# A change to a kernel

A Trainium2 kernel in raw Bass. Each change is traced through the code before it is run; then its result is given, and at the end why.

## The inputs

From the reference program:

~~~python
D_MODEL = 1024
BATCH = 1
SEQ = 256
DEPTH = 1
DEC_BATCH = 1
DEC_SEQ = 1024
PAST_LEN = 512
GRID_W = 64
HEAD_DIM = 128
N_HEADS = D_MODEL // HEAD_DIM
N_KV_HEADS = N_HEADS // 4
Q_BLOCK = 128
ROPE_THETA = 10000.0
ATTN_W = N_HEADS * HEAD_DIM
KV_W = N_KV_HEADS * HEAD_DIM
POOL_WINDOWS = (2, 4, 8, 16)
POOL_GROUPS = len(POOL_WINDOWS)
POOL_W = D_MODEL // 2
POOL_GC = POOL_W // POOL_GROUPS
IN_W = ATTN_W + 2 * KV_W + POOL_W + 2 * D_MODEL
N_EXP_GROUPS = 4
EXP_PER_GROUP = 4
N_EXPERTS = N_EXP_GROUPS * EXP_PER_GROUP
TOP_K = 2
D_EXPERT = 256
EPS = 1e-6
kernel_name = "hybrid_diffusion_prefix_gqa_pool_hiermoe_step"
_drawn_inputs = setup_inputs
def setup_inputs(seed: int = 0) -> dict:
    key = jax.random.key(seed)
    ks = jax.random.split(key, 26)
    f32 = jnp.float32
    nrm = lambda k, shape, s: jax.random.normal(k, shape, f32) * s
    return {
        'x_prompt': nrm(ks[0], (BATCH, SEQ, D_MODEL), 1.0),
        'x_sample': nrm(ks[1], (DEC_BATCH, DEC_SEQ, D_MODEL), 1.0),
        'cache_k': nrm(ks[2], (DEC_BATCH, DEPTH, PAST_LEN, N_KV_HEADS, HEAD_DIM), 1.0),
        'cache_v': nrm(ks[3], (DEC_BATCH, DEPTH, PAST_LEN, N_KV_HEADS, HEAD_DIM), 1.0),
        'c': nrm(ks[4], (DEC_BATCH, D_MODEL), 1.0),
        'c_ctx': nrm(ks[5], (D_MODEL,), 1.0),
        'norm1_g': 1.0 + nrm(ks[6], (DEPTH, D_MODEL), 0.02),
        'norm2_g': 1.0 + nrm(ks[7], (DEPTH, D_MODEL), 0.02),
        'w_ada': nrm(ks[8], (DEPTH, D_MODEL, 6 * D_MODEL), 0.5 * D_MODEL ** -0.5),
        'b_ada': nrm(ks[9], (DEPTH, 6 * D_MODEL), 0.02),
        'w_in': nrm(ks[10], (DEPTH, D_MODEL, IN_W), D_MODEL ** -0.5),
        'q_norm_g': 1.0 + nrm(ks[11], (DEPTH, HEAD_DIM), 0.02),
        'k_norm_g': 1.0 + nrm(ks[12], (DEPTH, HEAD_DIM), 0.02),
        'w_pool': nrm(ks[13], (DEPTH, POOL_GROUPS, POOL_GC, POOL_GC), POOL_GC ** -0.5),
        'pool_scale': 1.0 + nrm(ks[14], (DEPTH, POOL_W), 0.02),
        'w_branch_a': nrm(ks[15], (DEPTH, ATTN_W, D_MODEL), ATTN_W ** -0.5),
        'w_branch_b': nrm(ks[16], (DEPTH, POOL_W, D_MODEL), POOL_W ** -0.5),
        'w_out': nrm(ks[17], (DEPTH, D_MODEL, D_MODEL), D_MODEL ** -0.5),
        'w_router_group': nrm(ks[18], (DEPTH, D_MODEL, N_EXP_GROUPS), D_MODEL ** -0.5),
        'w_router_expert': nrm(ks[19], (DEPTH, D_MODEL, N_EXPERTS), D_MODEL ** -0.5),
        'w_exp_gate': nrm(ks[20], (DEPTH, N_EXPERTS, D_MODEL, D_EXPERT), D_MODEL ** -0.5),
        'w_exp_up': nrm(ks[21], (DEPTH, N_EXPERTS, D_MODEL, D_EXPERT), D_MODEL ** -0.5),
        'w_exp_down': nrm(ks[22], (DEPTH, N_EXPERTS, D_EXPERT, D_MODEL), D_EXPERT ** -0.5),
        'final_norm_g': 1.0 + nrm(ks[23], (D_MODEL,), 0.02),
    }
def setup_inputs(seed=0):
    import zlib
    import numpy as np
    out = dict(_drawn_inputs(seed))
    spreads = {}
    factors = {'cache_k': 8.0,
     'cache_v': 8.0,
     'norm1_g': 2.887,
     'norm2_g': 5.567,
     'q_norm_g': 8.0,
     'k_norm_g': 3.092,
     'pool_scale': 8.0,
     'final_norm_g': 2.902}
    for name, (base, spread) in spreads.items():
        noise = np.random.default_rng([zlib.crc32(name.encode()), seed]).standard_normal(out[name].shape)
        drawn = base * np.exp(spread * noise) if base else spread * noise
        out[name] = __import__('jax').numpy.asarray(drawn.astype(out[name].dtype))
    for name, factor in factors.items():
        out[name] = (out[name] * factor).astype(out[name].dtype)
    return out
~~~

## The kernel

This version passes the check below. Parts that the changes do not touch are left out, as marked.

~~~python
from collections import namedtuple
from contextlib import ExitStack
import numpy as np
import concourse.bass as bass
from concourse import mybir
ALU = mybir.AluOpType
ACT = mybir.ActivationFunctionType
AX = mybir.AxisListType
F32 = mybir.dt.float32
F32R = mybir.dt.float32r
I32 = mybir.dt.int32
P = 128
D = 1024
CTX, LAT, PAST = 256, 1024, 512
TOK = CTX + LAT
TILES = TOK // P
CTX_TILES = CTX // P
KC = D // P
HEADS, KV, HD = 8, 2, 128
GRP = HEADS // KV
# ... lines 21 to 23 left out
EG, EPG, NE, FE = 4, 4, 16, 256
NR = EG + NE
EPS = 1e-6
# ... lines 27 to 43 left out
class Tally:
    def __init__(self, eng, sem):
        self.eng, self.sem, self.n, self.extra = eng, sem, 0, 0
    def step(self, ins):
        ins.then_inc(self.sem, 1)
        self.n += 1
        self.eng.wait_ge(self.sem, self.extra + self.n)
    def enter(self, i, per):
        self.start, self.per, self.extra = self.n, per, i * per
# ... lines 53 to 55 left out
def build(nc, io, last_block=99):
    with ExitStack() as ctx:
        base = (nc.sbuf_base + 31) // 32 * 32
        def at(name, shape, dt, off):
            return nc.alloc_sbuf_tensor_at(name, shape, dt, offset=base + off)
# ... lines 61 to 65 left out
        KB = 1024
        RA, RHL, RKV, RW, RS, RC = 0, 40 * KB, 120 * KB, 176 * KB, 200 * KB, 205 * KB
        psum = ctx.enter_context(nc.psum_tensor("psum", [P, 4096], F32))
        small_at = [RC]
        def small(name, shape):
            n = 4 * int(np.prod(shape[1:]))
# ... lines 72 to 78 stand in the diff
        mods = small("mods", [P, 48, 2])
# ... lines 80 to 86 stand in the diff
        nsq = small("nsq", [P, TILES])
        ntmp = small("ntmp", [P, TILES])
        rmax = small("rmax", [P, 4])
        nmax = small("nmax", [P, 2, GRP])
        esum = small("esum", [P, 2, GRP])
        gate1 = small("gate1", [P, 4])
        einv = small("einv", [P, 2, GRP])
        short_max_, short_nmax, short_sum, short_inv = (small(n, [P, GRP]) for n in ("short_max", "short_nmax", "short_sum", "short_inv"))
# ... lines 95 to 97 left out
        xnT = at("xnT", [P, KC, TOK], F32, RKV)
        ada = [at(f"ada{j}", [P, KC, PAIR], F32, RKV + (40 + 8 * j) * KB) for j in range(2)]
# ... lines 100 to 114 left out
        dpool = at("dpool", [P, 4, TOK], F32, RKV)
        qT = at("qT", [P, HEADS, TOK], F32, RA)
        cos = at("cos", [P, LAT], F32, RKV + 28 * KB)
        sin = at("sin", [P, LAT], F32, RKV + 32 * KB)
# ... lines 119 to 124 stand in the diff
        kraw = [stage, at("kraw1", [P, TOK], F32, RKV + 40 * KB)]
        vraw = [stage, at("vraw1", [P, TOK], F32, RKV + 45 * KB)]
        kc_raw = at("kc_raw", [P, KV, PAST], F32, RKV + 50 * KB)
        gate_raw = at("gate_raw", [P, TOK], F32, RKV + 50 * KB)
        gst_late = [at(f"gst_late{j}", [P, TOK], F32, RW + (11 + 5 * j) * KB) for j in range(2)]
        sq_hi = at("sq_hi", [P, GRP, P], F32R, RW)
        sq_lo = at("sq_lo", [P, GRP, P], F32R, RW + 2 * KB)
        sprob = at("sprob", [P, GRP, CTX], F32, RW + 4 * KB)
        sprobT = [[at(f"sprobT{b}_{c}", [P, GRP * P], F32, (RS if b == 0 else RKV + 45 * KB) + 2 * c * KB) for c in range(2)] for b in range(2)]
# ... lines 134 to 141 stand in the diff
        ada_first = [sem(f"ada_first{b}") for b in range(8)]
        XP_PAIRS, GATE_PAIRS, Q_PAIRS = 2, 7, 4
        G0, Q0, K0, V0, L0 = 2, 9, 13, 14, 15
        N_PAIRS = 16
        def pass_wait(pool):
            pool.sem_inc(passed, 1)
        par_sets = (0, 1536)
        AUX = (3072, 3584)
        ROWS_AT = AUX[0]
        SCALE = HD ** -0.5
        SHORTS = 4
        SHORT_PV = 1024
        def turned_at(z, c):
# ... lines 155 to 160 stand in the diff
                    psum[:, par_sets[1] + 512 * (n % 3):par_sets[1] + 512 * (n % 3) + w].rearrange("p (t d) -> p t d", d=P))
        with nc.Block() as block:
            @block.sync
            def _(sp):
                sp.dma_start(cc[:], io["cvec"]).then_inc(s["c_in"], 16)
                for t in range(TILES):
# ... lines 167 to 169 left out
                    if t == 1:
                        sp.dma_start(vecs[:], io["vecs"]).then_inc(s["consts"], 16)
# ... lines 172 to 177 left out
                def load_w(n):
                    sp.wait_ge(s["w_lo1"], n)
                    sp.dma_start(w_raw[:], io["w_in"][bass.ds(n, 1)].rearrange("o p k n -> p (o k) n")).then_inc(s["w_in0"], 16)
                def load_ada(n, j):
# ... lines 182 to 185 left out
                    sp.dma_start(ada[j][:], io["w_ada"][bass.ds(2 * n + j, 1)].rearrange("o p k n -> p (o k) n")).then_inc(s[f"ada_in{j}"], 16)
# ... lines 187 to 191 left out
                for c in range(4):
                    if c:
                        sp.wait_ge(s["xp_used"], c)
                    sp.dma_start(icnt[:], io["icnt"][c:c + 1, :].broadcast_to([P, TOK])).then_inc(s["icnt_in"], 16)
# ... lines 196 to 199 left out
                def store_gate(i, j):
                    sp.wait_ge(s[f"gate_r{j}"], i + 1)
                    sp.dma_start(io["gates"][bass.ds(2 * i + j, 1)].rearrange("o p n -> p (o n)"), gst[j][:]).then_inc(s[f"gate_st{j}"], 16)
# ... lines 203 to 208 left out
                load_w(Q0)
                store_gate(GATE_PAIRS - 1, 0)
                store_gate(GATE_PAIRS - 1, 1)
                for c in range(4):
                    sp.wait_ge(s["py_out"], 3 * (c + 1))
                    sp.dma_start(io["poolT"][c], sq[c % 2][:]).then_inc(s["py_st"], 16)
                    sp.wait_ge(s["py_st"], 16 * (c + 1))
                    if c == 0:
                        sp.wait_ge(s["d_done"], 4)
                        sp.dma_start(cos[:], io["cos"]).then_inc(s["rope"], 16)
                        sp.dma_start(sin[:], io["sin"]).then_inc(s["rope"], 16)
                with sp.Fori(0, Q_PAIRS) as i:
# ... lines 221 to 229 stand in the diff
                sp.dma_start(io["out_v"][0], vraw[0][:, 0:CTX]).then_inc(s["vout0"], 16)
                sp.wait_ge(s["k_lo"], 2)
                sp.wait_ge(s["kout1"], 16)
                sp.dma_start(vals[:, TILES:KEY_TILES, :], io["cache_v"]).then_inc(s["cache_in"], 16)
                sp.wait_ge(s["v_raw"], 2)
                sp.dma_start(io["out_v"][1], vraw[1][:, 0:CTX]).then_inc(s["vout1"], 16)
# ... lines 236 to 239 left out
                sp.wait_ge(s["cache_in"], 16)
            @block.tensor
            def _(pe):
# ... lines 243 to 281 left out
                def project(n, j, hooks={}):
                    pe.wait_ge(s[f"w_hi{j}"], n + 1)
                    pe.wait_ge(s[f"w_lo{j}"], n + 1)
                    pe.wait_ge(s[f"ps_free{j}"], n)
                    for k in range(KC):
                        mm = project_k(j, k)
                        if k in hooks:
                            hooks[k]()
                    mm.then_inc(s[f"mm{j}"], 1)
# ... lines 291 to 329 left out
                with pe.Fori(0, GATE_PAIRS) as i:
                    for j in range(2):
                        project(i + G0, j, hooks={4: lambda: ada_block(i + 5, j), 7: lambda: ada_turn(i + 5, j)})
                pe.wait_ge(s["wpool_in"], 16)
                pe.wait_ge(s["d_done"], 4)
                pe.wait_ge(s["mods_b"], 1)
                def pooled(c):
                    for q, (g, w) in enumerate(GROUPS):
                        n = 3 * c + q
                        if n >= 2:
                            pe.wait_ge(s["py_out"], n - 1)
                        pe.matmul(psum[:, AUX[n % 2]:AUX[n % 2] + w], wpool[:, c, :], dpool[:, c, g:g + w],
                                  start=True, stop=True).then_inc(s["py_ps"], 1)
                project(Q0, 0, hooks={2 * c: lambda c=c: pooled(c) for c in range(4)})
                pe.wait_ge(s["py_out"], 12)
# ... lines 345 to 356 stand in the diff
                    mm.then_inc(s["rs_mm"], 1)
# ... lines 358 to 365 stand in the diff
                    j, (g, w) = n // 3, GROUPS[n % 3]
                    pe.wait_ge(s["v_raw"], 2)
                    if n >= 3:
                        pe.wait_ge(s["v_out_d" if n % 2 == 0 else "v_out_a"], (n - 1) // 2)
                    o = par_sets[1] + 512 * (n % 3)
                    for r in range(w // P):
                        mm = pe.transpose(psum[:, o + r * P:o + (r + 1) * P], vraw[j][:, g + r * P:g + (r + 1) * P], ident[:])
                    mm.then_inc(s["v_ps"], 1)
                def short_score(z):
                    pe.wait_ge(s["s_q"], 2 * z + 2)
                    if z:
# ... lines 377 to 383 stand in the diff
                        pe.matmul(o, sq_hi[:, g, :], kT_hi[:, kv, 0:CTX], start=True, stop=False)
                        pe.matmul(o, sq_hi[:, g, :], kT_lo[:, kv, 0:CTX], start=False, stop=False)
                        mm = pe.matmul(o, sq_lo[:, g, :], kT_hi[:, kv, 0:CTX], start=False, stop=True)
                    mm.then_inc(s["s_scored"], 1)
                def short_turn(z):
                    pe.wait_ge(s["s_normed"], z + 1)
                    if z == 0:
                        pe.wait_ge(s["v_out_a"], 3)
                        pe.wait_ge(s["v_out_d"], 3)
# ... lines 393 to 421 left out
            def _(act):
# ... lines 423 to 452 left out
                for n in range(XP_PAIRS):
                    for j in range(2):
# ... lines 455 to 457 left out
                        if n:
                            act.wait_ge(s["d_done"], j + 1)
# ... lines 460 to 463 left out
                        act.sem_inc(s[f"ps_free{j}"], 1)
                with act.Fori(0, GATE_PAIRS) as i:
                    for j in range(2):
                        act.wait_ge(s[f"mm{j}"], i + G0 + 1)
                        act.wait_ge(s[f"gate_st{j}"], 16 * i)
                        nc.scalar.activation(gst[j][:], psum[:, par_sets[j]:par_sets[j] + TOK], ACT.Sigmoid).then_inc(s[f"gate_r{j}"], 1)
                        act.wait_ge(s[f"gate_r{j}"], i + 1)
                        act.sem_inc(s[f"ps_free{j}"], 1)
                        split(i + G0 + 1, j)
                for c in range(4):
                    for q, (g, w) in enumerate(GROUPS):
                        n = 3 * c + q
                        act.wait_ge(s["py_ps"], n + 1)
                        if c >= 2:
                            act.wait_ge(s["py_st"], 16 * (c - 1))
                        nc.scalar.mul(sq[c % 2][:, g:g + w], psum[:, AUX[n % 2]:AUX[n % 2] + w],
                                      vecs[:, 66 + c:67 + c]).then_inc(s["py_out"], 1)
                def square(n, j):
                    act.wait_ge(s[f"mm{j}"], n + Q0 + 1)
                    if j == 0:
                        act.wait_ge(s["ss_mm"], 2 * n)
# ... lines 485 to 497 stand in the diff
                with act.Fori(0, Q_PAIRS) as i:
# ... lines 499 to 505 stand in the diff
                    root(4, j)
                def k_high(j):
                    act.wait_ge(s["k_fin"], j + 1)
                    nc.scalar.copy(kT_hi[:, j, 0:TOK], kraw[j][:]).then_inc(s["k_hi"], 1)
                def v_rows(j):
                    act.wait_ge(s[f"mm{j}"], V0 + 1)
                    act.wait_ge(s["k_lo"], j + 1)
                    act.wait_ge(s[f"kout{j}"], 16)
                    act.wait_ge(s["ss_mm"], 2 * Q_PAIRS + 1 + j)
                    nc.scalar.copy(vraw[j][:], psum[:, par_sets[j]:par_sets[j] + TOK]).then_inc(s["v_raw"], 1)
                    act.wait_ge(s["v_raw"], j + 1)
                    act.sem_inc(s[f"ps_free{j}"], 1)
                def v_out(n):
                    act.wait_ge(s["v_ps"], n + 1)
                    nc.scalar.copy(*v_chunk(n)).then_inc(s["v_out_a"], 1)
                def short_exp(z):
                    act.wait_ge(s["s_neg_max"], z + 1)
# ... lines 523 to 529 stand in the diff
                        act.wait_ge(s["v_ps"], 3 * z + 3)
                        act.wait_ge(s[f"vout{z}"], 16)
                    else:
                        act.wait_ge(s["s_pv"], z - 1)
                    nc.scalar.copy(sprobT[z % 2][0][:], psum[:, turned_at(z, 0):turned_at(z, 0) + 512]).then_inc(s["s_out_a"], 1)
                def short_values(z):
                    act.wait_ge(s["s_pv"], z + 1)
                    nc.scalar.copy(qT[:, z // 2 * GRP:(z // 2 + 1) * GRP, z % 2 * P:(z % 2 + 1) * P],
# ... lines 538 to 542 left out
                act.wait_ge(s["ck_in"], 16)
                nc.scalar.copy(kT_hi[:, :, TOK:KEYS], kc_raw[:]).then_inc(s["cache_hi"], 1)
                v_rows(1)
                split(L0, 1)
                act.wait_ge(s["q_fin"], HEADS)
                act.wait_ge(s["k_fin"], 2)
# ... lines 549 to 555 left out
                act.wait_ge(s["cache_lo"], 1)
# ... lines 557 to 567 left out
            def _(pool):
# ... lines 569 to 584 left out
                        nc.gpsimd.tensor_tensor(q_lat, q_lat, cos[:], ALU.mult).then_inc(s["q_cos"], 1)
                for j in range(2):
# ... lines 587 to 590 left out
                    nc.gpsimd.tensor_tensor(kraw[j][:, CTX:TOK], kraw[j][:, CTX:TOK], cos[:], ALU.mult).then_inc(s["q_cos"], 1)
                for j in range(2):
                    pool.wait_ge(s["k_hi"], j + 1)
                    nc.gpsimd.tensor_tensor(kT_lo[:, j, 0:TOK], kraw[j][:], kT_hi[:, j, 0:TOK], ALU.subtract).then_inc(s["k_lo"], 1)
                split(L0, 1)
                def short_split(z):
# ... lines 597 to 599 left out
                    else:
                        pool.wait_ge(s["w_lo1"], N_PAIRS)
                        pool.wait_ge(s["q_fin"], HEADS)
# ... lines 603 to 605 left out
                for z in range(SHORTS):
                    short_split(z)
                    if z == 0:
                        pool.wait_ge(s["cache_hi"], 1)
                        nc.gpsimd.tensor_tensor(kT_lo[:, :, TOK:KEYS], kc_raw[:], kT_hi[:, :, TOK:KEYS], ALU.subtract).then_inc(s["cache_lo"], 1)
            @block.vector
            def _(dve):
                own = Tally(dve, s["dve_c"])
                def inverse(r, a, t):
                    own.step(nc.vector.reciprocal(r, r))
                    own.step(nc.vector.tensor_tensor(t, r, r, ALU.mult))
                    own.step(nc.vector.tensor_tensor(t, t, a, ALU.mult))
# ... lines 618 to 624 stand in the diff
                own.step(nc.vector.tensor_tensor(cs[:], cs[:], cc[:], ALU.mult))
                own.step(nc.vector.memset(cs32[:], 0.0))
                own.step(nc.vector.tensor_copy(cs32[:, :, 0:2], cs[:]))
                dve.wait_ge(s["consts"], 32)
                own.step(nc.vector.reduce_sum(sel[:], ident[:].rearrange("p (j r) -> p r j", r=QUAD), AX.X))
                dve.sem_inc(s["c_silu"], 1)
# ... lines 631 to 645 left out
                def first_mods(i):
# ... lines 647 to 649 left out
                    dve.sem_inc(s["fa_mods"], 1)
# ... lines 651 to 707 left out
                for c in range(4):
# ... lines 709 to 725 left out
                    dve.sem_inc(s["xp_used"], 1)
# ... lines 727 to 729 left out
                    dve.sem_inc(s["d_done"], 1)
# ... lines 731 to 733 left out
                with dve.Fori(0, GATE_PAIRS) as i:
                    own.enter(i, 2)
                    for j in range(2):
                        loop_rows(i + 5, j)
                        loop_mods(i + 5, j)
# ... lines 739 to 783 stand in the diff
                    nc.vector.tensor_tensor(sprob[:], sprob[:], short_inv[:].unsqueeze(2).broadcast_to([P, GRP, CTX]), ALU.mult).then_inc(s["s_normed"], 1)
                def short_turned(z):
                    dve.wait_ge(s["s_turned"], 2 * z + 2)
                    if z < 2:
                        dve.wait_ge(s["v_ps"], 3 * z + 3)
# ... lines 789 to 792 left out
                def v_out(n):
                    dve.wait_ge(s["v_ps"], n + 1)
                    nc.vector.tensor_copy(*v_chunk(n)).then_inc(s["v_out_d"], 1)
                dve.wait_ge(s["q_fin"], HEADS)
                dve.wait_ge(s["k_lo"], 2)
# ... lines 798 to 840 left out
        ones_r = at("ones_r", [P, P], F32R, RS + 1792)
# ... lines 842 to 864 left out
        v_hi = at("v_hi", [P, KEY_TILES, KV * HD], F32R, RKV + 42 * KB)
        v_lo = at("v_lo", [P, KEY_TILES, KV * HD], F32R, RKV + 28 * KB)
        inv_row = at("inv_row", [P, GRP, P], F32, RW + 21 * KB)
        TP, PV, SPREAD = 2048, 3584, 1536
        for n in ("q_hi_r q_lo_r scored neg_max exped turned0 turned1 turned2 t_hi0 t_hi1 t_hi2 t_lo0 t_lo1 t_lo2 "
                  "pv_unit pv_out dve_c fill zero v_hi v_lo inv spread row").split():
            s["a_" + n] = sem("b2_" + n)
        for n in "gate0 gate1 st".split():
            s["c_" + n] = sem("b2_late_" + n)
# ... lines 874 to 879 stand in the diff
        def banks_scored(x, g):
            return 12 * x.u + 3 * g
        def chunks(x, g):
            return range(3 * g, 3 * g + 3)
        def over_units(eng, prologue, step, epilogue, own=None, per=0, merge_weights=lambda: None):
            prologue()
            for kv in range(KV):
                with eng.Fori(0, 3) as i:
                    if own:
                        own.enter(i, per)
                    for r in (1, 2):
                        w, x, n = (latent(2 * i + 8 * kv + r + d, kv)._replace(par=(r + d) % 2) for d in (-1, 0, 1))
# ... lines 892 to 923 left out
        sums = routed("sums", [P, NE, NE])
# ... lines 925 to 991 left out
        def over_experts(eng, step, own=None, per=0):
# ... lines 993 to 1022 left out
        with nc.Block() as block:
# ... lines 1024 to 1130 left out
                def step(e, q):
                    if more(e, 2):
                        load_gu(e + 2, q, 0)
                        load_gu(e + 2, q, 1)
                    if later(e, 1) and more(e, 1):
                        load_dn(e + 1, 1 - q)
# ... lines 1137 to 1166 left out
                def step(w, x, n, second=False):
                    if n is not None:
                        split(n, w)
# ... lines 1170 to 1194 left out
                def step(e, q):
                    if more(e, 2):
                        load_x(e + 2, 0)
                        load_x(e + 2, 1)
                    if later(e, 1):
                        add_y(e - 1, 0)
                        add_y(e - 1, 1)
# ... lines 1202 to 1292 left out
                def step(w, x, n, second=False):
                    for g in range(GRP):
                        block_(w, g)
                        if g < GRP - 1:
                            head(x, g + 1)
                    if n is not None:
                        head(n, 0)
                    tail(w)
# ... lines 1301 to 1456 left out
                def step(e, q):
                    if later(e, 2) and more(e, 1):
                        turn(e + 1, 0)
                    gate_up(e, q, 0)
                    if not later(e, 2):
                        turn(e + 1, 0)
                    if later(e, 1):
                        down(e - 1, 1 - q, 0)
                    if more(e, 1):
                        turn(e + 1, 1)
                    gate_up(e, q, 1)
                    if later(e, 1):
                        down(e - 1, 1 - q, 1)
# ... lines 1470 to 1516 left out
            def _(act):
                def head(x, g):
                    if g == 0 and (not isinstance(x.u, int) or x.u > 1):
                        for b in range(3):
                            act.wait_ge(s[f"a_turned{b}"], 4 * x.u - 4)
# ... lines 1522 to 1528 stand in the diff
                    nc.scalar.copy(pT_hi[b][g % 2][:], psum[:, TP + 512 * b:TP + 512 * b + 512]).then_inc(s[f"a_t_hi{b}"], 1)
                def row(x):
                    act.wait_ge(s["a_spread"], x.u + 1)
                    act.wait_ge(s["a_pv_out"], x.u + 1)
                    nc.scalar.copy(inv_row[:], psum[:, SPREAD:SPREAD + 512].rearrange("p (h n) -> p h n", n=P)).then_inc(s["a_row"], 1)
                def v_high(kv, g):
                    v = split_rows(kv, g)
                    nc.scalar.copy(v_hi[v], vals[v]).then_inc(s["a_v_hi"], 1)
                def step(w, x, n, second=False):
                    for g in range(GRP):
                        high(w, 3 * g + 1)
                        high(w, 3 * g + 2)
                        if g < GRP - 1:
                            high(w, 3 * g + 3)
                            head(x, g + 1)
                        if second:
                            v_high(1, g)
                    row(w)
                    if n is not None:
                        head(n, 0)
                    high(x, 0)
                def prologue():
                    act.sem_inc(s["a_row"], 1)
# ... lines 1552 to 1581 left out
                def b_high(n):
                    act.wait_ge(b_in[n % 4], 16 * (n // 4 + 1))
                    nc.scalar.copy(wb_hi[n % 4][:], wb_raw[n % 4][:]).then_inc(s["m_b_hi"], 1)
                def a_high(n):
                    act.wait_ge(s[f"m_a_in{n % 2}"], 16 * (n // 2 + 1))
                    nc.scalar.copy(wa_hi[n % 2][:], wa_raw[n % 2][:]).then_inc(s["m_a_hi"], 1)
                for c in range(KC):
                    if c in (2, 3):
                        act.wait_ge(s["m_pl_lo"], c + 1)
                    nc.scalar.copy(h_hi[:, c, :], qT[:, c, :]).then_inc(s["m_at_hi"], 1)
# ... lines 1592 to 1596 left out
                for c in range(KC):
                    act.wait_ge(landed[c], WO_IN)
                    nc.scalar.copy(wo_hi[c][:], wo_raw[c][:]).then_inc(s["m_wo_hi"], 1)
                    if 1 <= c < KC - 1:
                        a_high(c + 1)
                def high(t, ks=slice(0, KC)):
                    nc.scalar.copy(mh[t % 2][:, ks, :], merged[:, ks, t * P:(t + 1) * P]).then_inc(s["m_mh"], 1)
# ... lines 1604 to 1607 left out
                high(0, slice(KC - 1, KC))
                act.wait_ge(s["m_mmA"], KC)
                high(1)
# ... lines 1611 to 1617 stand in the diff
                        high(t + 2)
                    act.wait_ge(s["m_o_x1"], t + 1)
                    nc.scalar.activation(h2[t % 2][:], x1[:, t, :], ACT.Square, accum_out=ssq[:, t:t + 1]).then_inc(s["m_sq"], 1)
                    act.wait_ge(s["m_sq"], t + 1)
                    nc.scalar.activation(rstd[:, t:t + 1], ssq[:, t:t + 1], ACT.Sqrt, bias=eps[:], scale=1.0 / D).then_inc(s["m_rt"], 1)
                    act.wait_ge(s["m_turned"], t + 1)
                    act.wait_ge(s["m_logit"], t)
                    nc.scalar.copy(x1T[:].rearrange("p k n -> p (k n)"), psum[:, TURN:TURN + D]).then_inc(s["m_x1T"], 1)
# ... lines 1626 to 1630 left out
                for c in range(2):
                    act.wait_ge(s[f"e_gu_in0{c}"], 16)
                    nc.scalar.copy(gu_hi[0][:, c], gu_raw[0][:, c]).then_inc(s["e_gu_hi"], 1)
# ... lines 1634 to 1639 left out
                def gu_high(e, q, c):
                    act.wait_ge(s[f"e_gu_in{q}{c}"], 8 * (e - q) + 16)
                    nc.scalar.copy(gu_hi[q][:, c], gu_raw[q][:, c]).then_inc(s["e_gu_hi"], 1)
# ... lines 1643 to 1666 left out
                def step(e, q):
                    if later(e, 1) and more(e, 1):
                        x_high(e + 1, 1 - q, 0)
                    if more(e, 1):
                        gu_high(e + 1, 1 - q, 0)
                    from_low(e, 0)
                    if not later(e, 1):
                        x_high(1, 1, 0)
                        x_high(1, 1, 1)
                    sigmoid(e, 0)
                    hidden_high(e, q, 0)
                    if later(e, 1):
                        y_out(e - 1, 0)
                        if more(e, 1):
                            x_high(e + 1, 1 - q, 1)
                    if more(e, 1):
                        gu_high(e + 1, 1 - q, 1)
                    dn_high(e, q)
                    from_low(e, 1)
                    sigmoid(e, 1)
                    hidden_high(e, q, 1)
                    if later(e, 1):
                        y_out(e - 1, 1)
# ... lines 1690 to 1694 left out
                def body():
                    with act.Fori(0, SPARE) as i:
# ... lines 1697 to 1702 left out
                        nc.scalar.copy(hidT_s[:].rearrange("p c n -> p (c n)"), psum[:, HT_PS:HT_PS + 2 * T]).then_inc(s["o_hidT"], 1)
                        act.wait_ge(s["o_down"], i + 1)
                        nc.scalar.mul(yst[0][0:T, :], psum[0:T, Y_PS:Y_PS + D], w_slot[0:T, bass.ds(i + HOMES, 1)]).then_inc(s["o_y"], 1)
                    act.wait_ge(s["o_y"], SPARE)
                if_spare(act, body)
                act.sem_inc(s["f_clear"], 1)
                for t in range(TILES):
# ... lines 1710 to 1713 left out
                    nc.scalar.activation(junk[t % 2][:], total(t), ACT.Square, accum_out=ssq[:, t:t + 1]).then_inc(s["f_sq"], 1)
                    act.wait_ge(s["f_sq"], t + 1)
                    if t % 2:
                        nc.scalar.activation(rstd[:, t - 1:t + 1], ssq[:, t - 1:t + 1], ACT.Sqrt, bias=eps[:], scale=1.0 / D).then_inc(s["f_rt"], 1)
            @block.vector
            def _(dve):
                own = Tally(dve, s["a_dve_c"])
                def head(x, g):
                    at_ = lambda b: psum[:, scores_at(x, g) + keys_at(g, b):scores_at(x, g) + keys_at(g, b) + 512]
                    dve.wait_ge(s["a_scored"], banks_scored(x, g) + 1)
                    nc.vector.reduce_max(rmax[:, 0:1], at_(0), AX.X)
                    dve.wait_ge(s["a_scored"], banks_scored(x, g) + 2)
                    own.step(nc.vector.reduce_max(rmax[:, 1:2], at_(1), AX.X))
# ... lines 1727 to 1733 stand in the diff
                    dve.wait_ge(s[f"a_t_hi{b}"], uses(x, g) + 1)
                    nc.vector.tensor_tensor(pT_lo[b][g % 2][:], psum[:, TP + 512 * b:TP + 512 * b + 512], pT_hi[b][g % 2][:],
                                            ALU.subtract).then_inc(s[f"a_t_lo{b}"], 1)
                def inverse_sums(x):
                    if not first_unit(x):
                        dve.wait_ge(s["a_row"], x.u)
                    dve.wait_ge(s["a_exped"], 4 * x.u + GRP)
                    nc.vector.reciprocal(einv[:, x.par, :], esum[:, x.par, :]).then_inc(s["a_inv"], 1)
                def out(x):
                    dve.wait_ge(s["a_row"], x.u + 2)
                    dve.wait_ge(s["a_pv_unit"], x.u + 1)
                    nc.vector.tensor_tensor(qT[:, x.kv * GRP:(x.kv + 1) * GRP, bass.ds(x.tok, P)],
                                            psum[:, PV:PV + 512].rearrange("p (h n) -> p h n", n=P), inv_row[:], ALU.mult).then_inc(s["a_pv_out"], 1)
                def v_low(kv, g):
                    v = split_rows(kv, g)
                    dve.wait_ge(s["a_v_hi"], GRP * kv + g + 1)
                    nc.vector.tensor_tensor(v_lo[v], vals[v], v_hi[v], ALU.subtract).then_inc(s["a_v_lo"], 1)
                def step(w, x, n, second=False):
                    for g in range(GRP):
                        low(w, 3 * g + 1)
                        if g < GRP - 1:
                            head(x, g + 1)
                        elif n is not None:
                            head(n, 0)
                        low(w, 3 * g + 2)
                        if g < GRP - 1:
                            low(w, 3 * g + 3)
                        if second:
                            v_low(1, g)
                    inverse_sums(x)
                    out(w)
                    low(x, 0)
# ... lines 1766 to 2007 left out
                def step(e, q):
                    if later(e, 1) and more(e, 1):
                        x_low(e + 1, 1 - q, 0)
                    if more(e, 1):
                        gu_low(e + 1, 1 - q, 0)
                    if not later(e, 1):
                        x_low(1, 1, 0)
                        x_low(1, 1, 1)
                    hidden(e, 0)
                    hidden_low(e, q, 0)
                    if later(e, 1) and more(e, 1):
                        x_low(e + 1, 1 - q, 1)
                    if more(e, 1):
                        gu_low(e + 1, 1 - q, 1)
                    else:
                        dn_low(e, q)
                    hidden(e, 1)
                    hidden_low(e, q, 1)
                    if more(e, 1):
                        dn_low(e, q)
# ... lines 2028 to 2149 left out
~~~

## The check

Each version is built for the chip and then run in the instruction-level simulator with its race detector on. The run must end, and the outputs must be finite and agree with the reference within bounds. A version can fail by a data race, a semaphore race, a deadlock, NaN or inf, wrong values, a read of memory that it has not written, or a refusal by the build. The simulator fills memory that was never written with NaN and refuses most reads of bytes that still belong to an earlier tile. The race detector takes semaphore waits and drains, with what follows from them, as order. Queue order serves between TensorE's matmuls and transposes, except in the row-tile case below; on another engine it does not order a compute instruction's write after an earlier compute instruction's read, whatever the distance. It also counts as data races, when nothing orders them, two engines on one PSUM bank and 32-partition quadrant, reads included; two matmuls from different row tiles of one tiling mode into one bank and quadrant; and two Pool instructions in which different Q7 cores both read or both write the same 16 partitions, the cores being counted from each operand's start partition. A wait on an engine's compute instruction covers its earlier compute instructions. Most reads of SBUF or PSUM bytes last written under another tensor's name are refused, padding included.

## Change 1, to the kernel above

~~~diff
--- before.py
+++ after.py
@@ -72,7 +72,7 @@
             small_at[0] += (n + 31) // 32 * 32
             return at(name, shape, F32, small_at[0] - (n + 31) // 32 * 32)
         ident = small("ident", [P, P])
-        ones = small("ones", [P, P])
+        ones = small("ones", [P, 1])
         cc = small("cc", [P, KC, 2])
         cs = small("cs", [P, KC, 2])
         vecs = small("vecs", [P, 70])
@@ -80,7 +80,8 @@
         m1 = small("m1", [P, KC, 2])
         m2 = small("m2", [P, KC, 2])
         eps = small("eps", [P, 1])
-        neg_scale = small("neg_scale", [P, 1])
+        q_scale = small("q_scale", [P, TILES, HEADS])
+        q_neg = small("q_neg", [P, TILES, HEADS])
         ssq = small("ssq", [P, TILES])
         rstd = small("rstd", [P, TILES])
         rt = small("rt", [P, TILES])
@@ -119,6 +120,7 @@
         rtmp = at("rtmp", [P, LAT], F32, RKV + 36 * KB)
         sq = [at(f"sq{j}", [P, TOK], F32, RKV + (40 + 5 * j) * KB) for j in range(2)]
         rsb = at("rsb", [P, TOK], F32, RKV + 50 * KB)
+        q_ss = at("q_ss", [P, TILES, HEADS], F32, RKV + 55 * KB)
         kT_hi = at("kT_hi", [P, KV, KEYS], F32R, RKV)
         kT_lo = at("kT_lo", [P, KV, KEYS], F32R, RKV + 14 * KB)
         vals = at("vals", [P, KEY_TILES, KV * HD], F32, RKV + 28 * KB)
@@ -134,8 +136,8 @@
         s = {}
         for n in ("eps_r x_ss rs_used consts rope wpool_in icnt_in x_sq x_scaled xT_ps xT_outa xT_outd c_in c_sig c_silu fa_mm fa_rows fa_turn fa_mods ada_mm0 ada_mm1 ada_rows0 ada_rows1 ada_turn mods_r0 mods_r1 ada_in0 ada_in1 "
                   "mods_b h_raw h_hi_r h_lo_r w_in0 w_hi0 w_hi1 w_lo0 w_lo1 mm0 mm1 ps_free0 ps_free1 pad0 xp_in xp_used "
-                  "d_done gate_r0 gate_r1 gate_st0 gate_st1 py_ps py_out py_st sq_r0 sq_r1 ss_mm rt_sq rt_r rs_mm rs_out q_raw q_sin q_cos q_fin "
-                  "k_fin k_hi k_lo kout0 kout1 v_raw vout0 vout1 v_ps v_out_a v_out_d ck_in cache_in cache_hi cache_lo dve_c "
+                  "d_done gate_r0 gate_r1 gate_st0 gate_st1 py_ps py_out py_st sq_r0 sq_r1 ss_mm rt_sq rt_r rs_mm rs_out k_raw q_sin q_cos q_fin "
+                  "k_fin qs_used qs_in q_rt q_ready k_hi k_lo kout0 kout1 v_raw vout0 vout1 v_ps v_out_a v_out_d ck_in cache_in cache_hi cache_lo dve_c "
                   "s_q s_scored s_neg_max s_exped s_normed s_turned s_out_a s_out_d s_pv s_pv_out late_raw").split():
             s[n] = sem("b1_" + n)
         x_in = [sem(f"x_in{t}") for t in range(TILES)]
@@ -155,6 +157,8 @@
             return par_sets[z == 0] + 512 * c
         FIRST = (0, 4, 1, 5, 2, 6, 3, 7)
         X_BUFS = 4
+        def sums_at(n, j):
+            return par_sets[j] + TOK if isinstance(n, int) and n == Q_PAIRS else AUX[j]
         def v_chunk(n):
             j, (g, w) = n // 3, GROUPS[n % 3]
             return (vals[:, g // P:(g + w) // P, j * HD:(j + 1) * HD],
@@ -221,9 +225,9 @@
                     load_w(i + Q0 + 1)
                 load_w(V0)
                 for j in range(2):
-                    sp.wait_ge(s["q_raw"], HEADS + j + 1)
+                    sp.wait_ge(s["k_raw"], j + 1)
                     sp.dma_start(io["out_k"][j], kraw[j][:, 0:CTX]).then_inc(s[f"kout{j}"], 16)
-                sp.wait_ge(s["rs_used"], 2 * Q_PAIRS + 2)
+                sp.wait_ge(s["rs_used"], 2)
                 sp.dma_start(kc_raw[:], io["cache_k"]).then_inc(s["ck_in"], 16)
                 load_w(L0)
                 sp.wait_ge(s["v_raw"], 1)
@@ -345,12 +349,12 @@
                 def sums(n, j):
                     pe.wait_ge(s[f"sq_r{j}"], n + 1)
                     for t in range(TILES):
-                        a = par_sets[j] + TOK + t
-                        mm = pe.matmul(psum[:, a:a + 96], sq[j][:, t * P:(t + 1) * P], ones[:, 0:96], start=True, stop=True)
+                        a = sums_at(n, j) + t
+                        mm = pe.matmul(psum[:, a:a + 96], sq[j][:, t * P:(t + 1) * P], ones[:].broadcast_to([P, 96]), start=True, stop=True)
                     mm.then_inc(s["ss_mm"], 1)
                 def spread(n, j):
-                    pe.wait_ge(s["rt_r"], 2 * n + j + 1)
-                    pe.wait_ge(s["rs_out"], 2 * (2 * n + j))
+                    pe.wait_ge(s["rt_r"], j + 1)
+                    pe.wait_ge(s["rs_out"], 2 * j)
                     for t in range(TILES):
                         a = par_sets[j] + TOK + t * P if t < CTX_TILES else AUX[0] + (t - CTX_TILES) * P
                         mm = pe.transpose(psum[:, a:a + P], rt[:, t:t + 1].broadcast_to([P, P]), ident[:])
@@ -358,8 +362,8 @@
                 def hooks(n, j):
                     return {2: lambda: sums(n, j), 5: lambda: spread(n, j)}
                 with pe.Fori(0, Q_PAIRS) as i:
-                    project(i + Q0, 1, hooks=hooks(i, 0))
-                    project(i + Q0 + 1, 0, hooks=hooks(i, 1))
+                    project(i + Q0, 1, hooks={2: lambda: sums(i, 0)})
+                    project(i + Q0 + 1, 0, hooks={2: lambda: sums(i, 1)})
                 project(K0, 1, hooks=hooks(4, 0))
                 project(V0, 0, hooks=hooks(4, 1))
                 def turn_v(n):
@@ -377,7 +381,7 @@
                         pe.wait_ge(s["s_exped"], GRP * z)
                     else:
                         pe.wait_ge(s["k_lo"], 2)
-                        pe.wait_ge(s["rs_out"], 4 * Q_PAIRS + 4)
+                        pe.wait_ge(s["rs_out"], 4)
                     kv = z // 2
                     for g in range(GRP):
                         o = psum[:, AUX[0] + CTX * g:AUX[0] + CTX * (g + 1)]
@@ -485,13 +489,17 @@
                     else:
                         act.wait_ge(s["ss_mm"], 2 * n + 1)
                     nc.scalar.activation(sq[j][:], psum[:, par_sets[j]:par_sets[j] + TOK], ACT.Square).then_inc(s[f"sq_r{j}"], 1)
+                def sums_out(n, j):
+                    act.wait_ge(s["ss_mm"], 2 * n + j + 1)
+                    h = bass.ds(2 * n + j, 1)
+                    nc.scalar.copy(q_ss[:, :, h].rearrange("p t o -> p (t o)"), psum[:, sums_at(n, j):sums_at(n, j) + TILES]).then_inc(s["qs_in"], 1)
                 def root(n, j):
                     act.wait_ge(s["ss_mm"], 2 * n + j + 1)
-                    act.wait_ge(s["rs_mm"], 2 * n + j)
+                    act.wait_ge(s["rs_mm"], j)
                     nc.scalar.activation(rt[:], psum[:, par_sets[j] + TOK:par_sets[j] + TOK + TILES], ACT.Sqrt,
                                          bias=eps[:], scale=1.0 / HD).then_inc(s["rt_sq"], 1)
-                    act.wait_ge(s["rs_mm"], 2 * n + j + 1)
-                    act.wait_ge(s["rs_used"], 2 * n + j)
+                    act.wait_ge(s["rs_mm"], j + 1)
+                    act.wait_ge(s["rs_used"], j)
                     nc.scalar.copy(rsb[:, 0:CTX], psum[:, par_sets[j] + TOK:par_sets[j] + TOK + CTX]).then_inc(s["rs_out"], 1)
                     nc.scalar.copy(rsb[:, CTX:TOK], psum[:, AUX[0]:AUX[0] + LAT]).then_inc(s["rs_out"], 1)
                 act.wait_ge(s["py_st"], 64)
@@ -499,7 +507,9 @@
                     for j in range(2):
                         square(i, j)
                         split(i + Q0 + 1, j)
-                        root(i, j)
+                        sums_out(i, j)
+                act.wait_ge(s["qs_in"], HEADS)
+                nc.scalar.activation(q_scale[:], q_ss[:], ACT.Sqrt, bias=eps[:], scale=1.0 / HD).then_inc(s["q_rt"], 1)
                 for j in range(2):
                     square(4, j)
                     split(V0, j)
@@ -523,7 +533,7 @@
                     act.wait_ge(s["s_turned"], 2 * z)
                     for g in range(GRP):
                         nc.scalar.activation(sprob[:, g, :], psum[:, AUX[0] + CTX * g:AUX[0] + CTX * (g + 1)], ACT.Exp,
-                                             bias=short_nmax[:, g:g + 1], scale=SCALE, accum_out=short_sum[:, g:g + 1]).then_inc(s["s_exped"], 1)
+                                             bias=short_nmax[:, g:g + 1], scale=q_scale[:, z % 2, z // 2 * GRP + g:z // 2 * GRP + g + 1], accum_out=short_sum[:, g:g + 1]).then_inc(s["s_exped"], 1)
                 def short_turned(z):
                     act.wait_ge(s["s_turned"], 2 * z + 1)
                     if z < 2:
@@ -618,7 +628,6 @@
                     own.step(nc.vector.tensor_scalar(t, t, -0.5, 1.5, ALU.mult, ALU.add))
                     own.step(nc.vector.tensor_tensor(r, r, t, ALU.mult))
                 own.step(nc.vector.memset(eps[:], EPS))
-                own.step(nc.vector.memset(neg_scale[:], -SCALE))
                 dve.sem_inc(s["eps_r"], 1)
                 own.step(nc.vector.memset(ones[:], 1.0))
                 dve.wait_ge(s["c_sig"], 1)
@@ -739,45 +748,56 @@
                     own.leave(GATE_PAIRS)
                 norm_gain(m2, 4 * KC, 56)
                 dve.sem_inc(s["mods_b"], 1)
-                def norm_rope(n, j, dst_all, dst_parts):
-                    dve.wait_ge(s["rt_sq"], 2 * n + j + 1)
-                    own.step(nc.vector.tensor_scalar(nsq[:], psum[:, par_sets[j] + TOK:par_sets[j] + TOK + TILES], 1.0 / HD, EPS,
-                                                     ALU.mult, ALU.add))
-                    inverse(rt[:], nsq[:], ntmp[:])
-                    dve.sem_inc(s["rt_r"], 1)
-                    dve.wait_ge(s["rs_out"], 2 * (2 * n + j + 1))
-                    is_k = isinstance(n, int)
-                    own.step(nc.vector.scalar_tensor_tensor(out=dst_all, in0=psum[:, par_sets[j]:par_sets[j] + TOK],
-                                                            scalar=vecs[:, 64 + int(is_k):65 + int(is_k)], in1=rsb[:], op0=ALU.mult, op1=ALU.mult))
-                    dve.sem_inc(s[f"ps_free{j}"], 1)
-                    dve.sem_inc(s["rs_used"], 1)
-                    dve.sem_inc(s["q_raw"], 1)
+                def rope(n, j, dst_parts):
                     for a in range(0, P, 32):
                         b = a ^ 32
                         own.step(nc.vector.tensor_tensor(rtmp[a:a + 32, :], dst_parts(b, b + 32), sin[b:b + 32, :], ALU.mult))
                     dve.sem_inc(s["q_sin"], 1)
                     dve.wait_ge(s["q_cos"], 2 * n + j + 1)
                     own.step(nc.vector.tensor_tensor(dst_parts(0, P), dst_parts(0, P), rtmp[:], ALU.add))
+                def gain_rope(n, j, dst_all, dst_parts):
+                    dve.wait_ge(s[f"sq_r{j}"], n + 1)
+                    own.step(nc.vector.tensor_scalar(dst_all, psum[:, par_sets[j]:par_sets[j] + TOK], vecs[:, 64:65], None, ALU.mult))
+                    dve.sem_inc(s[f"ps_free{j}"], 1)
+                    rope(n, j, dst_parts)
+                def norm_rope(n, j, dst_all, dst_parts):
+                    dve.wait_ge(s["rt_sq"], j + 1)
+                    own.step(nc.vector.tensor_scalar(nsq[:], psum[:, par_sets[j] + TOK:par_sets[j] + TOK + TILES], 1.0 / HD, EPS,
+                                                     ALU.mult, ALU.add))
+                    inverse(rt[:], nsq[:], ntmp[:])
+                    dve.sem_inc(s["rt_r"], 1)
+                    dve.wait_ge(s["rs_out"], 2 * (j + 1))
+                    own.step(nc.vector.scalar_tensor_tensor(out=dst_all, in0=psum[:, par_sets[j]:par_sets[j] + TOK],
+                                                            scalar=vecs[:, 65:66], in1=rsb[:], op0=ALU.mult, op1=ALU.mult))
+                    dve.sem_inc(s[f"ps_free{j}"], 1)
+                    dve.sem_inc(s["rs_used"], 1)
+                    dve.sem_inc(s["k_raw"], 1)
+                    rope(n, j, dst_parts)
                 dve.wait_ge(s["rope"], 32)
                 dve.wait_ge(s["py_ps"], 12)
                 for j in range(2):
                     dve.wait_ge(s[f"gate_st{j}"], 16 * GATE_PAIRS)
                 with dve.Fori(0, Q_PAIRS) as i:
-                    own.enter(i, 24)
+                    own.enter(i, 12)
                     for j in range(2):
                         h = bass.ds(2 * i + j, 1)
-                        norm_rope(i, j, qT[:, h, :].rearrange("p o n -> p (o n)"),
+                        gain_rope(i, j, qT[:, h, :].rearrange("p o n -> p (o n)"),
                                   lambda a, b: qT[a:b, h, CTX:TOK].rearrange("p o n -> p (o n)"))
                         dve.sem_inc(s["q_fin"], 1)
                     own.leave(Q_PAIRS)
                 for j in range(2):
                     norm_rope(4, j, kraw[j][:], lambda a, b: kraw[j][a:b, CTX:TOK])
                     dve.sem_inc(s["k_fin"], 1)
+                dve.wait_ge(s["q_rt"], 1)
+                own.step(nc.vector.tensor_scalar(q_ss[:], q_ss[:], 1.0 / HD, EPS, ALU.mult, ALU.add))
+                inverse(q_scale[:], q_ss[:], q_neg[:])
+                own.step(nc.vector.tensor_scalar(q_scale[:], q_scale[:], SCALE, None, ALU.mult))
+                own.step(nc.vector.tensor_scalar(q_neg[:], q_scale[:], -1.0, None, ALU.mult))
                 def short_low(z):
                     dve.wait_ge(s["s_scored"], z + 1)
                     dve.wait_ge(s["s_exped"], GRP * z)
                     own.step(nc.vector.reduce_max(short_max_[:], psum[:, AUX[0]:AUX[0] + GRP * CTX].rearrange("p (g k) -> p g k", k=CTX), AX.X))
-                    nc.vector.tensor_scalar(short_nmax[:], short_max_[:], -SCALE, None, ALU.mult).then_inc(s["s_neg_max"], 1)
+                    nc.vector.tensor_tensor(short_nmax[:], short_max_[:], q_neg[:, z % 2, z // 2 * GRP:(z // 2 + 1) * GRP], ALU.mult).then_inc(s["s_neg_max"], 1)
                 def short_norm(z):
                     dve.wait_ge(s["s_exped"], GRP * (z + 1))
                     own.step(nc.vector.reciprocal(short_inv[:], short_sum[:]))
@@ -874,6 +894,9 @@
         def latent(u, kv):
             qt = u - 8 * kv
             return Unit(u, kv, (qt + CTX_TILES) * P, None, LAT_KEYS, CTX)
+        def row_of_q(table, x, g):
+            h = x.kv * GRP + g
+            return table[:, bass.ds(x.u - 8 * x.kv + CTX_TILES, 1), h:h + 1].rearrange("p t h -> p (t h)")
         units = [latent(u, u // 8)._replace(par=u % 2) for u in range(16)]
         def uses(x, g):
             return 4 * x.u + g
@@ -1522,7 +1545,7 @@
                         act.wait_ge(s["a_inv"], x.u - 1)
                     act.wait_ge(s["a_neg_max"], 4 * x.u + g + 1)
                     nc.scalar.activation(prob[x.par][:, g, 0:x.keys], psum[:, scores_at(x, g):scores_at(x, g) + x.keys], ACT.Exp, bias=nmax[:, x.par, g:g + 1],
-                                         scale=SCALE, accum_out=esum[:, x.par, g:g + 1]).then_inc(s["a_exped"], 1)
+                                         scale=row_of_q(q_scale, x, g), accum_out=esum[:, x.par, g:g + 1]).then_inc(s["a_exped"], 1)
                 def high(x, c):
                     b, g = c % 3, c // 3
                     act.wait_ge(s[f"a_turned{b}"], uses(x, g) + 1)
@@ -1611,7 +1634,7 @@
                 act.wait_ge(s["m_last"], len(GROUPS))
                 act.wait_ge(s["m_consts"], 16)
                 nc.scalar.copy(before_r[:], tabs["before"]).then_inc(s["m_casts"], 1)
-                nc.scalar.copy(ones_r[:], ones[:]).then_inc(s["m_casts"], 1)
+                nc.scalar.copy(ones_r[:], ones[:].broadcast_to([P, P])).then_inc(s["m_casts"], 1)
                 for t in range(TILES):
                     if t + 2 < TILES:
                         act.wait_ge(s["m_mmO"], t + 1)
@@ -1727,7 +1750,7 @@
                     own.step(nc.vector.tensor_tensor(rmax[:, 3:4], rmax[:, 0:1], rmax[:, 1:2], ALU.max))
                     dve.wait_ge(s["a_scored"], banks_scored(x, g) + 3)
                     own.step(nc.vector.reduce_max(rmax[:, 2:3], at_(2), AX.X))
-                    nc.vector.scalar_tensor_tensor(nmax[:, x.par, g:g + 1], rmax[:, 2:3], rmax[:, 3:4], neg_scale[:],
+                    nc.vector.scalar_tensor_tensor(nmax[:, x.par, g:g + 1], rmax[:, 2:3], rmax[:, 3:4], row_of_q(q_neg, x, g),
                                                    ALU.max, ALU.mult).then_inc(s["a_neg_max"], 1)
                 def low(x, c):
                     b, g = c % 3, c // 3
~~~

### Trace

1. The hunks, in order.
- `ones` shrinks to [P,1]. `neg_scale` goes; `q_scale` and `q_neg` [P,10,8] arrive. `q_ss` goes at RKV+55 KB.
- Semaphores: `q_raw` goes; `k_raw qs_used qs_in q_rt q_ready` arrive.
- `sums_at` puts the Q sums in `AUX[j]` (banks 6, 7) and the K sums at `par_sets[j] + TOK` (banks 2, 5).
- SP waits `k_raw` j+1 and `rs_used` 2.
- PE: broadcast `ones`; `spread` recounted and dropped for Q; `short_score` waits `rs_out` 4.
- ACT: `sums_out` replaces `root` for Q; one Sqrt covers all heads; the Exp scales become per row.
- DVE: `gain_rope` for Q, `norm_rope` for K, the tail building `q_scale` and `q_neg`, and new maxima factors.
- Block 2: `row_of_q`, the Exp scale, the `nmax` factor, and `ones_r` from a broadcast.

2. Algebra. The per-token factor 1/rms is constant over a head's 128 channels, so it commutes with the gain and with RoPE. Scores have queries on partitions, so a [P,1] scale per tile and head is the right shape. The factor is positive, so max(raw)·(-q_scale) equals the negated maximum of the scaled scores. The values agree in exact arithmetic.

3. Layout of the sums. For tile t the matmul writes 96 columns from AUX[j]+t. The write for t+1 begins one column later, so column t keeps tile t's sum, with token on partition. Tile 9 ends at column 105, inside the bank. `sums_out` copies ten columns to `q_ss[:, t, 2n+j]`. Head 2n+j is also the one written by `qT[:, h, :]`. `short_exp` for z takes tile z % 2 and head z//2·4+g, matching `short_values`. `row_of_q` takes tile u-8kv+2, matching `latent`'s token `(qt + CTX_TILES) * P`. Indices agree.

4. Can PE overwrite AUX before ACT has copied it? `sums(1,0)` waits `sq_r0` ≥ 2. That increment is `square(1,0)`, behind `sums_out(0,0)` on ACT, and a wait on an engine's compute instruction covers its earlier compute instructions. `sums(0,1)` uses bank 7 while `sums_out(0,0)` reads bank 6. On the first trip `pe.wait_ge(s["py_out"], 12)` clears the pooled reads. After the last, `spread(4,0)` writes both AUX banks, but waits `rt_r` ≥ 1, from DVE after `rt_sq` ≥ 1, from ACT after `sums_out(3,1)`. No conflict.

5. Is `par_sets[j]` freed too soon, now that DVE frees it before the sums leave? The sums no longer sit there. DVE waits `sq_r{j}` n+1, so ACT's square has finished reading the banks, then reads, then `own.step` waits, then increments `ps_free`. `project` therefore follows both readers. Meanwhile ACT's square of the other j and PE's projection writes are in the other three banks. Counts: V0=14 needs 2+7+4+1 increments, which is 14. Closed.

6. Progress through the Q loop. ACT runs square(i,0), split(·,0), sums_out(i,0), square(i,1), split(·,1), sums_out(i,1). `sums_out(0,0)` needs `ss_mm` 1, from `project(Q0,1)`, whose weights were split before the loop. `sums_out(0,1)` needs `ss_mm` 2, from `project(Q0+1,0)`, whose weights come from the split two places earlier and whose `ps_free0` comes from DVE after `sq_r0`. At i=3 the same project is K0, with `split(K0,0)` also issued earlier. The unseen Pool lines supply `w_lo`; the printed exchange keeps `q_sin` before the wait on `q_cos`. No cycle in the printed lines.

7. The K counters. `rs_mm`, `rs_out`, `rt_r`, `rt_sq`, `rs_used` now count K only. `spread(4,0)`: rt_r 1, rs_out 0; `spread(4,1)`: rt_r 2, rs_out 2. `root(4,1)` waits rs_mm 1 before rewriting `rt`, then rs_mm 2 and rs_used 1. DVE waits rs_out 2, then 4. SP's `rs_used` 2 guards `kc_raw` over `rsb`; `short_score`'s rs_out 4 guards AUX. `ss_mm` still ends at 10, the maximum `v_rows` wants. All reach their totals.

8. Tally. `gain_rope` makes 1 step, then four sine products and one add: 6 per head, 12 per trip, matching `own.enter(i, 12)`. The old figure, 24, was twice 1+5+1+4+1.

9. Who owns the bytes of `q_ss`? It takes 320 bytes at RKV+55 KB. `rsb` and `gate_raw` end at 55 KB; `kc_raw` at 54; `sq[1]` and `vraw[1]` at 50. If PAIR is 256, `ada1` covers 48 to 56 KB, but `sums_out` follows PE's gate-loop reads through `ss_mm`. All 80 columns are written by eight copies before the Sqrt, which waits `qs_in` 8. `v_hi` covers 42 to 56 KB only in the next block. DVE rewrites `q_ss` after `q_rt`, so after ACT's read. Closed on printed tensors; lines 100 to 114 are left out.

10. `q_scale` and `q_neg`. ACT writes `q_scale`; DVE waits `q_rt`, and `inverse` writes `q_neg` as scratch before reading it. Each DVE step waits for itself. `short_exp` waits `s_neg_max`, a later DVE instruction, so it sees the final `q_scale`. Block 2 reads come after the block ends. `short_low` waits `s_exped` 4z before rewriting `short_nmax`.

11. Does DVE write `qT` earlier than before, over RA bytes still in use? It now waits `sq_r0` 1, which follows `mm0` ≥ Q0+1, hence PE through the first Q projection, and the gate stores are waited for separately. Only `project(Q0,1)` lost its place in the chain, and its printed hook reads `sq`, at RKV+40 KB and up. Closed.

12. Legality. A zero-step moving operand fits an access pattern; the stationary `sq` block is unchanged. The Trainium skill (ScalarE: Activation LUTs) says an ACTIVATE takes scale and bias as immediates or per-partition pointers, so the Exp scales are legal. `nmax` keeps [P,1] operands, all in SBUF from partition 0. `"p t o -> p (t o)"` joins a stride-8 dimension to one of size 1; the kernel already merges a size-1 axis with a non-matching stride in `"o p k n -> p (o k) n"`, there a leading one.

13. Space. `ones` saves 480 bytes, `neg_scale` 32; the two tables add 640: net +128. Printed small tensors sum to 2752 bytes above RC=205 KB, 320 short of 208 KB, but base and lines 95 to 97 are left out, so the total cannot be formed. The net of four more semaphores cannot be totalled either.

14. Weighing. No fault follows from the printed lines. The riskiest new access is PE's reuse of the AUX banks against ACT's `sums_out`, closed by `pe.wait_ge(s[f"sq_r{j}"], n + 1)`. What remains is a build refusal over space or semaphores, which nothing printed shows. The forecast is a pass.

Verdict before the run: it passes the check (chance of passing: 80 in 100).

### Result

The version passed the check. It also gave the right result on a Trainium2 chip.

## Why change 1 passed

A near version failed with a data race:

~~~text
PsumBankConflict: PSUM bank conflict (core 0): Activation READ(psum) and the earlier DVE READ(psum) both use PSUM bank 0, partitions 0-31, and nothing orders them: the earlier instruction is DVE instruction #171 and engine Activation is only synchronized with DVE instructions through #170.
[cut]
~~~

From that version to this one:

~~~diff
--- before.py
+++ after.py
@@ -158,4 +158,6 @@
         FIRST = (0, 4, 1, 5, 2, 6, 3, 7)
         X_BUFS = 4
+        def sums_at(n, j):
+            return par_sets[j] + TOK if isinstance(n, int) and n == Q_PAIRS else AUX[j]
         def v_chunk(n):
             j, (g, w) = n // 3, GROUPS[n % 3]
@@ -348,5 +350,5 @@
                     pe.wait_ge(s[f"sq_r{j}"], n + 1)
                     for t in range(TILES):
-                        a = par_sets[j] + TOK + t
+                        a = sums_at(n, j) + t
                         mm = pe.matmul(psum[:, a:a + 96], sq[j][:, t * P:(t + 1) * P], ones[:].broadcast_to([P, 96]), start=True, stop=True)
                     mm.then_inc(s["ss_mm"], 1)
@@ -491,5 +493,5 @@
                     act.wait_ge(s["ss_mm"], 2 * n + j + 1)
                     h = bass.ds(2 * n + j, 1)
-                    nc.scalar.copy(q_ss[:, :, h].rearrange("p t o -> p (t o)"), psum[:, par_sets[j] + TOK:par_sets[j] + TOK + TILES]).then_inc(s["qs_in"], 1)
+                    nc.scalar.copy(q_ss[:, :, h].rearrange("p t o -> p (t o)"), psum[:, sums_at(n, j):sums_at(n, j) + TILES]).then_inc(s["qs_in"], 1)
                 def root(n, j):
                     act.wait_ge(s["ss_mm"], 2 * n + j + 1)
@@ -755,7 +757,6 @@
                     own.step(nc.vector.tensor_tensor(dst_parts(0, P), dst_parts(0, P), rtmp[:], ALU.add))
                 def gain_rope(n, j, dst_all, dst_parts):
-                    dve.wait_ge(s[f"mm{j}"], n + Q0 + 1)
+                    dve.wait_ge(s[f"sq_r{j}"], n + 1)
                     own.step(nc.vector.tensor_scalar(dst_all, psum[:, par_sets[j]:par_sets[j] + TOK], vecs[:, 64:65], None, ALU.mult))
-                    dve.wait_ge(s[f"sq_r{j}"], n + 1)
                     dve.sem_inc(s[f"ps_free{j}"], 1)
                     rope(n, j, dst_parts)
~~~

Both ACT's `square` and DVE's `gain_rope` read `psum[:, par_sets[j]:par_sets[j] + TOK]`. The deciding rule, in the PSUM page and the check's text, is that two engines on one bank and quadrant must be ordered, reads included.

Here `dve.wait_ge(s[f"sq_r{j}"], n + 1)` stands before the `tensor_scalar`, so DVE reads only once the square is complete. The next square of that set waits `mm{j}`, whose project waits `ps_free{j}`, which DVE raises after its read.

The near version let DVE read after `mm{j}` alone and waited for `sq_r{j}` only afterwards, which protected `ps_free{j}` but not the read. Its message fits: an Activation READ and a DVE READ on bank 0, with ACT synchronized with DVE only through #170 and not #171. The pair is likely `square` and the `tensor_scalar` at j = 0; the message does not name it.

`sums_at` guards a sibling overlap: sums left at `par_sets[j] + TOK` share bank 2 or 5 with the head's last columns, so `sums_out` could meet DVE's read there, and PE's sums writes could too. The message does not show that overlap, and it was not run separately. By the PSUM page, colliding readers mostly get wrong data on the chip; the near version's chip behaviour is not run.

The trace in hindsight. Step 5 decided it: "ACT's square has finished reading the banks, then reads" is the order that the near version lacked.

Step 6 is false in "the split two places earlier": `project(Q0+1,0)` uses `split(i + Q0 + 1, 0)`, which stands four places before `sums_out(0,1)` in the listed order. It is still earlier, so the conclusion holds.

Steps 6, 9 and 13 leaned on left-out lines: Pool's `w_lo`, lines 100 to 114, and the space total. The pass settles those doubts, and the legality of step 12's broadcast operand and stride merge, for the build. Step 14 names the AUX reuse as riskiest; the near run shows the shared read of `par_sets[j]` to be the place that broke.

To carry over. When a change lets a second engine read a PSUM bank directly after the matmul, check that its wait on the other engine's read stands before its own read, not merely before the bank is released, since two reads also collide.
